# A change to a kernel

A Trainium2 kernel in Tile for eight cores. Each change is traced through the code before it is run; then its result is given, and at the end why.

## The inputs

From the reference program:

~~~python
D_MODEL = 1024
BATCH = 1
SEQ = 512
DEPTH = 2
GRID_W = 64
CTX_LEN = 256
N_MIXERS = 2
N_HEADS = 16
HEAD_DIM = D_MODEL // N_HEADS
NA_KH = 8
NA_KW = 16
SWA_KV_HEADS = 4
SWA_GROUP = N_HEADS // SWA_KV_HEADS
SWA_WINDOW = 128
SWA_BLOCK = 128
D_FF = 4 * D_MODEL
ROPE_BASE = 10000.0
NORM_EPS = 1e-6
NEG_INF = -1e30
N_NA_LAYERS = (DEPTH + 1) // 2
N_SWA_LAYERS = DEPTH // 2
kernel_name = "hybrid_natten_swa_prefix_dit"
_drawn_inputs = setup_float32
def setup_float32(seed: int = 0) -> dict:
    key = jax.random.key(0)
    ks = jax.random.split(key, 24)
    f = jnp.float32
    d = D_MODEL
    kv_w = SWA_KV_HEADS * HEAD_DIM
    def nrm(k, shape, scale):
        return jax.random.normal(k, shape, f) * scale
    return {
        "x": nrm(ks[0], (BATCH, SEQ, d), 1.0),
        "c": nrm(ks[1], (BATCH, d), 1.0),
        "ctx": nrm(ks[2], (BATCH, CTX_LEN, d), 1.0),
        "c_ctx": nrm(ks[3], (d,), 1.0),
        "ada_w": nrm(ks[4], (DEPTH, d, 6 * d), 0.5 * d ** -0.5),
        "ada_b": nrm(ks[5], (DEPTH, 6 * d), 0.02),
        "g_mix": 1.0 + nrm(ks[6], (DEPTH, d), 0.02),
        "g_mlp": 1.0 + nrm(ks[7], (DEPTH, d), 0.02),
        "mlp_w1": nrm(ks[8], (DEPTH, d, D_FF), d ** -0.5),
        "mlp_w2": nrm(ks[9], (DEPTH, D_FF, d), D_FF ** -0.5),
        "na_wqkv": nrm(ks[10], (N_NA_LAYERS, d, 3 * d), d ** -0.5),
        "na_q_gain": 1.0 + nrm(ks[11], (N_NA_LAYERS, HEAD_DIM), 0.02),
        "na_k_gain": 1.0 + nrm(ks[12], (N_NA_LAYERS, HEAD_DIM), 0.02),
        "na_rpb": nrm(ks[13], (N_NA_LAYERS, N_HEADS, 2 * NA_KH - 1, 2 * NA_KW - 1), 0.1),
        "na_wo": nrm(ks[14], (N_NA_LAYERS, d, d), d ** -0.5),
        "swa_wqkv": nrm(ks[15], (N_SWA_LAYERS, d, d + 2 * kv_w), d ** -0.5),
        "swa_q_gain": 1.0 + nrm(ks[16], (N_SWA_LAYERS, HEAD_DIM), 0.02),
        "swa_k_gain": 1.0 + nrm(ks[17], (N_SWA_LAYERS, HEAD_DIM), 0.02),
        "swa_sink": nrm(ks[18], (N_SWA_LAYERS, N_HEADS), 0.5),
        "swa_wo": nrm(ks[19], (N_SWA_LAYERS, d, d), d ** -0.5),
    }
def setup_float32(seed=0):
    import zlib
    import numpy as np
    out = dict(_drawn_inputs(seed))
    spreads = {}
    factors = {'g_mix': 8.0,
     'g_mlp': 4.422,
     'na_q_gain': 8.0,
     'na_k_gain': 8.0,
     'na_rpb': 8.0,
     'swa_q_gain': 8.0,
     'swa_k_gain': 8.0,
     'swa_sink': 8.0}
    for name, (base, spread) in spreads.items():
        noise = np.random.default_rng([zlib.crc32(name.encode()), seed]).standard_normal(out[name].shape)
        drawn = base * np.exp(spread * noise) if base else spread * noise
        out[name] = __import__('jax').numpy.asarray(drawn.astype(out[name].dtype))
    for name, factor in factors.items():
        out[name] = (out[name] * factor).astype(out[name].dtype)
    return out
def setup_inputs():
    return {k: jnp.asarray(v).astype(jnp.bfloat16) for k, v in setup_float32(0).items()}
~~~

## The kernel

This version passes the check below. Parts that the changes do not touch are left out, as marked.

~~~python
import numpy as np
import ml_dtypes
from concourse import mybir
import concourse.bass as bass
BF = mybir.dt.bfloat16
F32 = mybir.dt.float32
FR = mybir.dt.float32r
I32 = mybir.dt.int32
AF = mybir.ActivationFunctionType
ALU = mybir.AluOpType
AX = mybir.AxisListType
G8 = [list(range(8))]
ALL = ("core_a", "core_b", "hbm")
EPS = 1e-6
NEG = -1e30
MAGIC = 1597463007
def input_shard_spec():
    return {
        "c": (None, ALL),
        "c_ctx": (ALL,),
        "ada_w": (None, ALL, None),
        "na_rpb": (None, ALL, None, None),
        "na_wo": (None, None, ALL),
        "swa_wo": (None, None, ALL),
        "swa_sink": (None, ALL),
        "mlp_w1": (None, None, ALL),
        "mlp_w2": (None, ALL, None),
    }
def _consts():
# ... lines 30 to 32 left out
    p = np.arange(128)[::-1]
    ci = (p // 8)[:, None, None]
    m = np.zeros((128, 3, 32, 8), np.float32)
    for t, (c0, k0) in enumerate(((0, 0), (16, 8), (48, 32))):
        c = c0 + ci
        cs = np.clip(c - 8, 0, 48)
        kk = k0 + kc
# ... lines 40 to 56 left out
def kernel(tc, ins, outs):
    nc = tc.nc
    V, S, P, T = nc.vector, nc.scalar, nc.gpsimd, nc.tensor
# ... lines 60 to 65 left out
    with ExitStack() as es:
        ET = mybir.EngineType
        es.enter_context(tc.manual_schedule(engines={ET.PE, ET.Activation, ET.DVE}))
        pool = es.enter_context(tc.sbuf_pool(name="sb", bufs=1))
        work = es.enter_context(tc.sbuf_pool(name="wk", bufs=2))
        psp = es.enter_context(tc.psum_pool(name="ps", bufs=4))
        pss = es.enter_context(tc.psum_pool(name="pS", bufs=2))
        cnt = [0]
        def sb(shape, dt, name=None):
            cnt[0] += 1
            return pool.tile(shape, dt, name=name or f"t{cnt[0]}")
        def wk(shape, dt, tag, bufs=2):
            cnt[0] += 1
            return work.tile(shape, dt, name=f"w{cnt[0]}", tag=tag, bufs=bufs)
        def tg(shape, dt, tag):
            cnt[0] += 1
            return pool.tile(shape, dt, name=f"g{cnt[0]}", tag=tag)
        def ps(shape, dt=F32):
            cnt[0] += 1
            return psp.tile(shape, dt, name=f"p{cnt[0]}", tag="ps")
        def psS(dt=F32):
            cnt[0] += 1
            return pss.tile([128, 1024], dt, name=f"s{cnt[0]}", tag="S")
        narrow = [False]
        def aux():
            return ps([128, 512]) if narrow[0] else psS()
        def after(inst, dep):
            tc.add_manual_dep(inst.ins, dep.ins.name, mybir.DependencyInfo(
                mybir.DependencyClass.Sync, mybir.DependencyReason.DATA), reason="load order")
        def bcast(dst, src, pat, stream, kind="repeat"):
            with tc.collective(replica_groups=G8, shared_outs=[dst], sems=1, stream=stream) as cc:
                (recv,) = cc.sems
                inc = cc.remote_dma_broadcast_einops(dst, src, remote_sem=recv, **{kind: pat})
                return cc.wait_inc(recv, inc, acquire=[dst])
        AGP = "R p f -> S p R f"
# ... lines 101 to 103 left out
        big = sb([128, 512 + 768], BF, "big")
        idb, rev = big[:, 0:128], big[:, 128:256]
        mlo, mup = big[:, 256:384], big[:, 384:512]
        vc = sb([2, 128], BF, "vc")
# ... lines 108 to 125 left out
        def wq_load(m):
            return nc.sync.dma_start(out=wq0[:, :, m * 128:m * 128 + 128],
                                     in_=ins["na_wqkv"][0].rearrange("(k p) f -> p k f", p=128)[:, :, bass.ds(pid * 128 + m * 1024, 128)])
# ... lines 129 to 134 left out
        idr = sb([128, 128], FR, "idr")
        V.tensor_copy(idr[:], idb)
        epst = sb([128, 1], F32, "epst")
        V.memset(epst[:], EPS)
        vps = ps([128, 2], BF)
        T.transpose(vps[:], vc[:], idb[0:2, 0:2])
        sil = sb([128, 2], F32, "sil")
        S.activation(sil[:], vps[:], AF.Silu)
# ... lines 143 to 145 left out
        V.tensor_tensor(s4[:, 2:4], sil[:], s4[:, 0:2], ALU.subtract)
        pm = ps([128, 16, 4])
        for i in range(16):
            T.matmul(pm[:, i, :], adaw0[:, i * 128:i * 128 + 128], s4[:], start=True, stop=True)
# ... lines 150 to 159 left out
        X = sb([128, 2, 272], BF, "X")
# ... lines 161 to 166 left out
        nc.sync.dma_start(out=sinkr[:], in_=ins["swa_sink"][:, :])
        gb = sb([128, 2, 64], BF, "gb")
        nc.sync.dma_start(out=gb[:, 0, :], in_=ins["swa_q_gain"][0, :].partition_broadcast(128))
        nc.sync.dma_start(out=gb[:, 1, :], in_=ins["swa_k_gain"][0, :].partition_broadcast(128))
        rope = sb([128, 2, 4, 64], F32, "rope")
        nc.sync.dma_start(out=rope[:].rearrange("p a b c -> p (a b c)"), in_=rope_d[:, :])
        chain = [p0g, p0g]
        def chained(inst, depth=2):
            after(inst, chain[-depth])
            chain.append(inst)
        chained(nc.sync.dma_start(out=adaw0[:, 2048:4096], in_=ins["ada_w"][0, :, 2048:4096]))
        chained(nc.sync.dma_start(out=adaw0[:, 4096:6144], in_=ins["ada_w"][0, :, 4096:6144]))
        wo, w1, w2 = {}, {}, {}
        def load_layer(i):
            depth = 2 - i
            wo[i] = sb([128, 8, 128], BF)
            w1[i] = sb([128, 8, 512], BF) if i == 0 else tg([128, 8, 512], BF, "whi0")
            w2[i] = sb([128, 4, 1024], BF) if i == 0 else tg([128, 4, 1024], BF, "whi1")
            chained(nc.sync.dma_start(out=wo[i][:], in_=ins["na_wo" if i == 0 else "swa_wo"][0].rearrange("(k p) f -> p k f", p=128)), depth)
            w1v = ins["mlp_w1"][i].rearrange("(k p) f -> p k f", p=128)
            w2v = ins["mlp_w2"][i].rearrange("(k p) f -> p k f", p=128)
            for q in range(2):
                chained(nc.sync.dma_start(out=w1[i][:, q * 4:q * 4 + 4, :], in_=w1v[:, q * 4:q * 4 + 4, :]), depth)
            for q in range(2):
                chained(nc.sync.dma_start(out=w2[i][:, q * 2:q * 2 + 2, :], in_=w2v[:, q * 2:q * 2 + 2, :]), depth)
        load_layer(0)
        uG = {"C": tg([128, 8, 256], BF, "ugC"), "L": tg([128, 8, 512], BF, "ugL")}
        ms0 = {"C": sb([128, 2], F32), "L": sb([128, 4], F32)}
        def x_in(c, key, t0, g, ev):
            pt = psS(BF)
            for e in range(2):
                for j in range(2):
                    T.transpose(pt[:, e * 256 + j * 128:e * 256 + j * 128 + 128], xt[c][:, j, (g * 2 + e) * 128:(g * 2 + e) * 128 + 128], idb)
            dst = uG[key][:, g * 2:g * 2 + 2, t0 * 128:t0 * 128 + 256]
            src = pt[:, 0:512].rearrange("p (e t) -> p e t", e=2)
            if ev is V:
                V.tensor_copy(dst, src)
            else:
                S.copy(dst, src)
        def x_sq(c, key, t0):
            for j in range(2):
                sq = wk([128, 1024], BF, "sq", 1)
                S.activation(sq[:], xt[c][:, j, :], AF.Square, accum_out=ms0[key][:, t0 + j:t0 + j + 1])
        SQ = {}
        def ssq_send(c):
            pq = ps([128, 2])
            for j in range(2):
                T.matmul(pq[:, j:j + 1], SQ[c][:, j * 128:j * 128 + 128], onesc[:], start=True, stop=True)
            def post():
                own_ = sb([128, 2], F32)
                V.tensor_copy(own_[:], pq[:])
                allq = sb([128, 8, 2], F32)
                bcast(allq[:], own_[:], AGP, "q" + c)
                QQ[c] = allq
            return post
        def stats_a(ms, nt, v):
            epsms = sb([128, nt], F32)
            V.tensor_scalar(epsms[:], ms[:], EPS / 1024, EPS * EPS, ALU.mult, ALU.add)
            ln = sb([128, nt], F32)
            S.activation(ln[:], ms[:], AF.Ln, bias=epst[:], scale=1.0 / 1024)
            st2 = sb([128, nt, 2], BF)
            P.memset(st2[:], 0.0)
            S.activation(st2[:, :, v], ln[:], AF.Exp, scale=0.5)
            rstd = sb([128, nt], F32)
            S.activation(rstd[:], ln[:], AF.Exp, scale=-0.5)
            r2 = sb([128, nt], FR)
            S.activation(r2[:], ln[:], AF.Exp, scale=-1.0)
            return dict(nt=nt, rstd=rstd, r2=r2, epsms=epsms, st2=st2)
        def stats_b(st):
            nt = st["nt"]
            pr = aux()
            for j in range(nt):
                T.matmul(pr[0:2, j * 128:j * 128 + 128], st["st2"][:, j, :], idb, start=True, stop=True)
            rows = sb([2, nt * 128], BF)
            st["rows"] = rows
            return lambda: S.copy(rows[:], pr[0:2, 0:nt * 128])
        def st_a(c):
            ms = sb([128, 2], F32)
            V.tensor_reduce(ms[:], QQ[c][:].rearrange("p r j -> p j r"), AX.X, ALU.add)
            ST[c] = stats_a(ms, 2, VV[c])
        def st_b(c):
            return stats_b(ST[c])
        QQ, ST = {}, {}
        VV = {"C": 1, "A": 0, "B": 0}
        sx = {}
        for g in range(4):
            x_in("C", "C", 0, g, V)
        x_sq("C", "C", 0)
        vps = psS(BF)
        T.transpose(vps[:, 0:24], vecA[:], idb[0:24, 0:24])
        vA = sb([128, 24], F32, "vA")
        V.tensor_copy(vA[:], vps[:, 0:24])
        mod0 = sb([128, 2, 8, 2], F32, "mod0")
        V.tensor_reduce(mod0[:].rearrange("p j s v -> p (j s v)"), part0G[:].rearrange("p r f -> p f r"), AX.X, ALU.add)
        V.tensor_tensor(mod0[:], mod0[:], vA[:, 0:16].rearrange("p (j s) -> p j s", j=2).unsqueeze(3).to_broadcast([128, 2, 8, 2]), ALU.add)
        a0 = sb([128, 8, 2], F32, "a0")
        V.scalar_tensor_tensor(a0[:], mod0[:, 1], 1.0, vA[:, 16:24].unsqueeze(2).to_broadcast([128, 8, 2]), ALU.add, ALU.mult)
        sh0 = sb([128, 8, 2], BF, "sh0")
        V.tensor_copy(sh0[:], mod0[:, 0])
        def brow(shG, w, width):
            pb = aux()
            for k in range(8):
                T.matmul(pb[0:2, 0:width], shG[:, k, :], w[:, k, :], start=(k == 0), stop=(k == 7))
            r = sb([2, width], BF)
            return r, lambda: S.copy(r[:], pb[0:2, 0:width])
        def do(f):
            p = f()
            if p:
                p()
        whi, wlo = {}, {}
        def fold(v):
            whi[v] = tg([128, 8, 384], BF, f"whi{v}")
            wlo[v] = tg([128, 8, 256], BF, f"wlo{v}")
            for k in range(8):
                if v == 1 and k % 2 == 0:
                    S.activation(whi[v][:, k, :], wq0[:, k, :], AF.Copy, scale=a0[:, k, v:v + 1])
                else:
                    V.tensor_scalar(whi[v][:, k, :], wq0[:, k, :], a0[:, k, v:v + 1], None, ALU.mult)
        def fold_lo(v):
            for k in range(8):
                V.scalar_tensor_tensor(wlo[v][:, k, :], wq0[:, k, 0:256], a0[:, k, v:v + 1], whi[v][:, k, 0:256], ALU.mult, ALU.subtract)
        fold(1)
        fold_lo(1)
        fold(0)
        own = {}
        def own_mods(layer, adaw, js, stream):
            nm = len(js)
            pmS = aux()
            pm = pmS[:, 0:32 * nm].rearrange("p (s m v) -> p s m v", s=8, m=nm)
            for s in range(8):
# ... lines 297 to 304 left out
        def own_mods2(layer, rec, js):
            vT = vBT[:]
            nm = len(js)
            md = sb([128, nm, 2], F32)
            V.tensor_reduce(md[:].rearrange("p m v -> p (m v)"), rec[:].rearrange("p r f -> p f r"), AX.X, ALU.add)
            V.tensor_tensor(md[:], md[:], vT[:, layer * 6 + js[0]:layer * 6 + js[-1] + 1].unsqueeze(2).to_broadcast([128, nm, 2]), ALU.add)
            for mi, j in enumerate(js):
                own[layer, j] = md[:, mi, :]
        def amul(layer, j, grow):
            a = sb([128, 2], F32)
            V.tensor_scalar(a[:], own[layer, j], 1.0, vBT[:, grow - 24:grow - 23], ALU.add, ALU.mult)
            return a
        def gather_sh(lst, stream):
            n = len(lst)
            s_ = sb([128, n, 2], F32)
            for i, (l, j) in enumerate(lst):
                V.tensor_copy(s_[:, i, :], own[l, j])
            g = sb([128, 8, n * 2], F32)
            bcast(g[:], s_[:].rearrange("p n v -> p (n v)"), AGP, stream)
            return g
        def gather_sh2(g, n):
            res = []
            for i in range(n):
                b = sb([128, 8, 2], BF)
                V.tensor_copy(b[:], g[:, :, i * 2:i * 2 + 2])
                res.append(b)
            return res
        gqk = sb([128, 1], F32, "gqk")
        vBT = sb([128, 18], F32, "vBT")
        def vec_t():
            vps = psS(BF)
            T.transpose(vps[:, 0:18], vec[:], idb[0:18, 0:18])
            V.tensor_copy(vBT[:], vps[:, 0:18])
            V.scalar_tensor_tensor(gqk[:], vBT[:, 16:17], 0.125, vBT[:, 17:18], ALU.mult, ALU.mult)
        def warm(n):
            w = aux()
            for _ in range(n):
                T.matmul(w[:, 0:256], idb, big[:, 0:256], start=True, stop=True)
        QB = {}
        qT = {"C": sb([128, 256], FR, "qTC"), "L": tg([128, 512], FR, "qTL")}
# ... lines 345 to 348 left out
        def qkv0_hi(c, v, tiles, zs, ks):
            for k in ks:
                for z, j in zip(zs, tiles):
                    T.matmul(z[:], uG[c][:, k, j * 128:j * 128 + 128], whi[v][:, k, :], start=(k == 0), stop=False)
        def qkv0_lo(c, v, tiles, zs, ks):
            for k in ks:
                for z, j in zip(zs, tiles):
                    T.matmul(z[:, 0:256], uG[c][:, k, j * 128:j * 128 + 128], wlo[v][:, k, :], start=False, stop=False)
        def qkv0_b(c, zs, tiles):
            st = sx[c]
            for i, j in enumerate(tiles):
                T.matmul(zs[i][:], st["rows"][:, j * 128:j * 128 + 128], b0[:], start=False, stop=True)
        def qkv0_fin(c, zs, tiles, late=False):
            st = sx[c]
            nt = len(tiles)
            ss = wk([128, nt, 4], F32, f"ss{nt}")
            ln = wk([128, nt, 4], F32, f"ln{nt}")
            rq = wk([128, nt * 4], F32, f"rq{nt}")
            for i, j in enumerate(tiles):
                sq = wk([128, 256], F32, "qsq")
                S.activation(sq[:], zs[i][:, 0:256], AF.Square)
                V.tensor_reduce(ss[:, i, :], sq[:].rearrange("p (h d) -> p h d", h=4), AX.X, ALU.add)
            for i, j in enumerate(tiles):
                S.activation(ln[:, i, :], ss[:, i, :], AF.Ln, bias=st["epsms"][:, j:j + 1], scale=1.0 / 64)
            S.activation(rq[:], ln[:].rearrange("p a b -> p (a b)"), AF.Exp, scale=-0.5)
            def post():
                qns = []
                for i, j in enumerate(tiles):
                    qn = wk([128, 256], FR, "qn", 4)
                    qns.append(qn)
                    V.tensor_tensor(qn[:].rearrange("p (h d) -> p h d", h=4), zs[i][:, 0:256].rearrange("p (h d) -> p h d", h=4),
                                    rq[:, i * 4:i * 4 + 4].unsqueeze(2).to_broadcast([128, 4, 64]), ALU.mult)
                for i, j in enumerate(tiles):
                    S.activation(Vt[c, j][:], zs[i][:, 256:384], AF.Copy, scale=st["rstd"][:, j:j + 1])
                QB["q"] = qns
                return qns
            return post if late else post()
        def qkv0_tr(c, qns, tiles):
            pt = aux()
            for i, qn in enumerate(qns):
                T.matmul(pt[:, i * 128:i * 128 + 128], qn[:, 0:128], idr[:], start=True, stop=True)
                T.matmul(pt[:, 256 + i * 128:384 + i * 128], qn[:, 128:256], idr[:], start=True, stop=True)
            tok = slice(tiles[0] * 128, tiles[0] * 128 + 256)
            def post():
                S.activation(qT[c][:, tok], pt[:, 0:256], AF.Copy, scale=gqk[:])
                V.tensor_copy(kT[c][:, tok], pt[:, 256:512])
            return post
        ucnt = [0]
        class Unit:
            def __init__(self, smm, n, vts, po, hh, post, o=0):
                self.o = o
                self.smm, self.n, self.vts, self.po, self.hh, self.post = smm, n, vts, po, hh, post
                self.i = ucnt[0]
                ucnt[0] += 1
            def s(self):
                self.sp = psS()
                self.smm(self.sp)
            def mx(self):
                self.nm = wk([128, 1], F32, "nm", 4)
                V.reduce_max(self.nm[:], self.sp[:, self.o:self.o + self.n], AX.X, negate=True)
                self.pr = wk([128, 641], BF, "pr", 3)
                self.l = wk([128, 1], F32, "l", 4)
                S.activation(self.pr[:, 0:self.n], self.sp[:, self.o:self.o + self.n], AF.Exp, bias=self.nm[:], accum_out=self.l[:])
            def norm(self):
                w = len(self.vts) * 128
                V.reciprocal(self.l[:], self.l[:])
                self.pn = wk([128, 640], BF, "pn", 3)
                V.tensor_scalar(self.pn[:, 0:w], self.pr[:, 0:w], self.l[:], None, ALU.mult)
            def tr(self):
                w = len(self.vts) * 128
                tp = ps([128, w], BF)
                for t in range(len(self.vts)):
                    T.transpose(tp[:, t * 128:t * 128 + 128], self.pn[:, t * 128:t * 128 + 128], idb)
                self.PT = wk([128, 640], BF, "PT", 4)
                if self.i % 4:
                    S.copy(self.PT[:, 0:w], tp[:])
                else:
                    V.tensor_copy(self.PT[:, 0:w], tp[:])
            def pv(self):
                hh = self.hh
                if hh == 0:
                    self.po.append(ps([128, 128]))
                po = self.po[0]
                for t, vt in enumerate(self.vts):
                    T.matmul(po[hh * 64:hh * 64 + 64, :], vt, self.PT[:, t * 128:t * 128 + 128], start=(t == 0), stop=(t == len(self.vts) - 1))
        def run_units(us, fills, lag):
# ... lines 435 to 455 left out
            for p in later:
                p()
            narrow[0] = False
        oT = {c: sb([128, 256], BF, "oT" + c) for c in "CAB"}
        oG = {}
        def ag_o(c):
            oG[c] = tg([128, 8, 256], BF, "re" + c)
            bcast(oG[c][:], oT[c][:], AGP, c)
        def ev_o(c, b, last):
            def f(po):
                V.tensor_copy(oT[c][:, b * 128:b * 128 + 128], po[:])
                if last:
                    ag_o(c)
            return f
        def units_ctx():
            us = []
            for b in range(2):
                po = []
                for hh in range(2):
                    hs = slice(hh * 64, hh * 64 + 64)
                    def smm(sp, hs=hs, b=b):
                        T.matmul(sp[:, 0:256], qT["C"][hs, b * 128:b * 128 + 128], kT["C"][hs, :], start=True, stop=True)
                    us.append(Unit(smm, 256, [Vt["C", j][:, hs] for j in range(2)], po, hh, ev_o("C", b, b == 1) if hh else None))
            return us
        def units_lat():
            us = []
            for b in range(4):
# ... lines 483 to 485 left out
                for hh in range(2):
                    hs = slice(hh * 64, hh * 64 + 64)
                    def smm(sp, hs=hs, b=b, hh=hh, w0=w0):
                        q = qT["L"][hs, b * 128:b * 128 + 128]
                        T.matmul(sp[:, 0:256], rev, Bt[:, hh, (0, 1, 1, 2)[b], :], start=True, stop=False)
                        T.matmul(sp[:, 0:256], q, kT["L"][hs, w0:w0 + 256], start=False, stop=True)
                        T.matmul(sp[:, 256:512], q, kT["C"][hs, :], start=True, stop=True)
                    us.append(Unit(smm, 512, [t[:, hs] for t in (*vl, Vt["C", 0], Vt["C", 1])], po, hh,
                                   ev_o("AB"[b // 2], b % 2, b % 2 == 1) if hh else None))
            return us
        warm(10)
        zC = [ps([128, 384]) for _ in range(2)]
        qkv0_hi("C", 1, (0, 1), zC, range(8))
        for g in range(4):
# ... lines 500 to 505 left out
        fold_lo(0)
        zA = [ps([128, 384]) for _ in range(2)]
        for g in range(4):
            qkv0_hi("L", 0, (0, 1), zA, (2 * g, 2 * g + 1))
# ... lines 510 to 520 left out
        vec_t()
        zB = [ps([128, 384]) for _ in range(2)]
        HB = lambda ks: qkv0_hi("L", 0, (2, 3), zB, ks)
        LB = lambda ks: (lambda: qkv0_lo("L", 0, (2, 3), zB, ks))
# ... lines 525 to 532 left out
        def fin_b():
            qkv0_b("L", zB, (2, 3))
            return qkv0_fin("L", zB, (2, 3), True)
        def tr_b():
            do(lambda: qkv0_tr("L", QB["q"], (2, 3)))
            for i, s_ in enumerate((64, 192, 320)):
                a, b = s_ // 128, s_ // 128 + 1
                P.tensor_copy(Vs[i][0:64, :], Vt["L", a][64:128, :])
                P.tensor_copy(Vs[i][64:128, :], Vt["L", b][0:64, :])
        def mods_0():
            QB["rec"] = own_mods(0, adaw0, [2, 3, 4, 5], "m")
# ... lines 544 to 550 left out
        def mods0_a():
            own_mods2(0, QB["rec"], [2, 3, 4, 5])
            a_mlp0[0] = amul(0, 4, 38)
            g0[0] = gather_sh([(0, 3)], "m")
        def mods0_b():
            sh_m0[0] = gather_sh2(g0[0], 1)[0]
        hin = {"C": xTo["C"][:], "A": xTo["L"][:, 0:256], "B": xTo["L"][:, 256:512]}
        H, HID, PART, REC, T2 = {}, {}, {}, {}, {}
        def put_u(c, u):
            g = tg([128, 8, 256], BF, "ug" + c)
            bcast(g[:], u[:], AGP, c)
            uG[c] = g
        def put_sq(c, hn):
            SQ[c] = wk([128, 256], BF, "sqs", 3)
            S.activation(SQ[c][:], hn, AF.Square)
        def send_u(c, hn, a, v):
            u = tg([128, 256], BF, "us" + c)
            S.activation(u[:], hn, AF.Copy, scale=a[:, v:v + 1])
            put_u(c, u)
            put_sq(c, hn)
        GA = {}
        def wo_u(c, layer, a):
            v = VV[c]
            if layer not in GA:
                GA[layer] = sb([128, 2], F32)
                V.tensor_tensor(GA[layer][:], own[layer, 2], a[:], ALU.mult)
            ha = wk([128, 256], F32, "ha")
            S.activation(ha[:], hin[c], AF.Copy, scale=a[:, v:v + 1])
            py = ps([128, 256])
            for r in range(8):
                T.matmul(py[:], wo[layer][:, r, :], oG[c][:, r, :], start=(r == 0), stop=(r == 7))
            def post():
                u = tg([128, 256], BF, "us" + c)
                V.scalar_tensor_tensor(u[:], py[:], GA[layer][:, v:v + 1], ha[:], ALU.mult, ALU.add)
                put_u(c, u)
                hn = sb([128, 256], F32)
                V.scalar_tensor_tensor(hn[:], py[:], own[layer, 2][:, v:v + 1], hin[c], ALU.mult, ALU.add)
                H[c] = hn
                put_sq(c, hn[:])
            return post
        PZ = {}
        def mlp1_k(c, layer, ms):
            for m in ms:
                if m % 2 == 0:
                    PZ[c] = ps([128, 512])
                pz = PZ[c, m] = PZ[c][:, m % 2 * 256:m % 2 * 256 + 256]
                ms_ = slice(m * 128, m * 128 + 128)
                for k in range(8):
                    T.matmul(pz, w1[layer][:, k, ms_], uG[c][:, k, :], start=(k == 0 and m % 2 == 0), stop=False)
        def mlp1_b(c, layer, brows, ms):
            if c not in HID or HID[c][1] != layer:
                HID[c] = (tg([128, 4, 256], BF, "hi" + c), layer)
            hid = HID[c][0]
            for m in ms:
                T.matmul(PZ[c, m], brows[:, m * 128:m * 128 + 128], ST[c]["rows"][:], start=False, stop=(m % 2 == 1))
            def post():
                for m in ms:
                    rl = wk([128, 256], F32, "rl", 3)
                    S.activation(rl[:], PZ[c, m], AF.Relu)
                    V.tensor_tensor(hid[:, m, :], rl[:], rl[:], ALU.mult)
            return post
        def mlp1(c, layer, brows, ms):
            mlp1_k(c, layer, ms)
            return mlp1_b(c, layer, brows, ms)
        def mlp2(c, layer, s2s):
            hid = HID[c][0]
            if 0 in s2s:
                PART[c] = tg([128, 8, 256], BF, "ug" + c)
            part = PART[c]
            for s2 in s2s:
                pz = ps([128, 512])
                for e in range(2):
                    s_ = s2 * 2 + e
                    for m in range(4):
                        T.matmul(pz[:, e * 256:e * 256 + 256], w2[layer][:, m, s_ * 128:s_ * 128 + 128], hid[:, m, :], start=(m == 0), stop=(m == 3))
                dst = part[:, s2 * 2:s2 * 2 + 2, :].rearrange("p s f -> p (s f)")
                if s2 % 2:
                    V.tensor_copy(dst, pz[:])
                else:
                    S.copy(dst, pz[:])
        def a2a(c, layer):
            rec = tg([128, 8, 256], BF, "re" + c)
            bcast(rec[:], PART[c][:], A2AP, c, kind="rearrange")
            REC[c] = rec
            pr2 = psS()
            for j in range(2):
                T.matmul(pr2[:, j * 128:j * 128 + 128], ST[c]["r2"][:, j:j + 1].to_broadcast([128, 128]), idr[:], start=True, stop=True)
            t2 = tg([128, 256], F32, "t2" + c)
            S.activation(t2[:], pr2[:, 0:256], AF.Copy, scale=own[layer, 5][:, VV[c]:VV[c] + 1])
            T2[c] = t2
        def red_mm(c):
            py = ps([128, 256])
            for r in range(8):
                T.matmul(py[:], idb, REC[c][:, r, :], start=(r == 0), stop=(r == 7))
            return py
        def red(c):
            py = red_mm(c)
            tmp = wk([128, 256], F32, "rt", 3)
            V.tensor_tensor(tmp[:], py[:], T2[c][:], ALU.mult)
            return tmp
        bm = {}
        def bm0():
            bm[0], cp = brow(sh_m0[0], w1[0], 512)
            return cp
        mods_0()
        run_units(units_ctx() + units_lat(), {
            0: [LB(range(8)), lambda: do(lambda: qkv0_tr("L", qnA, (0, 1))), lambda: warm(12)],
            1: [fin_b, lambda: warm(5)],
            2: [lambda: warm(4)],
            3: [tr_b, lambda: warm(4)],
            4: [mods0_a, lambda: warm(4)],
            5: [lambda: warm(4)],
            6: [lambda: warm(4)],
            7: [mods0_b, lambda: wo_u("C", 0, a_mlp0[0])],
            8: [bm0],
            9: [lambda: ssq_send("C"), lambda: warm(4)],
            10: [lambda: mlp1_k("C", 0, (0,))],
            11: [lambda: st_a("C"), lambda: mlp1_k("C", 0, (1,))],
            12: [lambda: do(lambda: wo_u("A", 0, a_mlp0[0])), lambda: st_b("C")],
            13: [lambda: mlp1_b("C", 0, bm[0], (0, 1)), lambda: mlp1("C", 0, bm[0], (2, 3))],
        }, 2)
        a_mlp0 = a_mlp0[0]
        adaw1 = tg([128, 6144], BF, "adaw")
        wq1 = tg([128, 8, 256], BF, "wlo1")
        for q in range(3):
            chained(nc.sync.dma_start(out=adaw1[:, q * 2048:q * 2048 + 2048], in_=ins["ada_w"][1, :, q * 2048:q * 2048 + 2048]), 1)
        wv = ins["swa_wqkv"][0].rearrange("(k p) f -> p k f", p=128)
        chained(nc.sync.dma_start(out=wq1[:, :, 0:128], in_=wv[:, :, bass.ds(pid * 128, 128)]), 1)
        nc.sync.dma_start(out=wq1[:, :, 128:192], in_=wv[:, :, bass.ds((pid // 2) * 64 + 1024, 64)])
        nc.sync.dma_start(out=wq1[:, :, 192:256], in_=wv[:, :, bass.ds((pid // 2) * 64 + 1280, 64)])
        load_layer(1)
        do(lambda: wo_u("B", 0, a_mlp0))
        mlp2("C", 0, (0, 1))
        do(lambda: ssq_send("A"))
        mlp2("C", 0, (2, 3))
        a2a("C", 0)
        st_a("A")
        mlp1_k("A", 0, (0,))
        do(lambda: st_b("A"))
        mlp1_k("A", 0, (1,))
        do(lambda: mlp1_b("A", 0, bm[0], (0, 1)))
        do(lambda: ssq_send("B"))
        do(lambda: mlp1("A", 0, bm[0], (2, 3)))
        gbq = sb([128, 2, 64], F32, "gbq")
        P.tensor_scalar(gbq[:, 0, :], gb[:, 0, :], 0.125, None, ALU.mult)
        P.tensor_copy(gbq[:, 1, :], gb[:, 1, :])
        rA = sb([128, 4, 3, 64], F32, "rA")
        rB = sb([128, 4, 3, 64], F32, "rB")
        gsw = gbq[:].rearrange("p g (a s f) -> p g a s f", a=2, s=2)
        for j in range(4):
            for h_ in range(3):
                P.tensor_tensor(rA[:, j, h_], gbq[:, h_ // 2], rope[:, 0, j], ALU.mult)
                for s_ in range(2):
                    P.tensor_tensor(rB[:, j, h_].rearrange("p (a s f) -> p a s f", a=2, s=2)[:, :, s_, :],
                                    gsw[:, h_ // 2, :, 1 - s_, :],
                                    rope[:, 1, j].rearrange("p (a s f) -> p a s f", a=2, s=2)[:, :, s_, :], ALU.mult)
        h1 = sb([128, 512], F32, "h1")
        h1v = h1[:].rearrange("p (r c) -> p r c", r=8)
        def h_next(c, ci):
            ha = wk([128, 256], F32, "ha")
            S.activation(ha[:], H[c][:], AF.Copy, scale=a_mix1[:, 0:1])
            t2a = wk([128, 256], F32, "t2a")
            S.activation(t2a[:], T2[c][:], AF.Copy, scale=a_mix1[:, 0:1])
            py = red_mm(c)
            tu = wk([128, 256], F32, "rt", 3)
            V.tensor_tensor(tu[:], py[:], t2a[:], ALU.mult)
            u = tg([128, 256], BF, "us" + c)
            V.tensor_tensor(u[:], tu[:], ha[:], ALU.add)
            g = tg([128, 8, 256], BF, "ug" + c)
            bcast(g[:], u[:], AGP, c)
            uG[c] = g
            t_ = wk([128, 256], F32, "rt", 3)
            V.tensor_tensor(t_[:], py[:], T2[c][:], ALU.mult)
            hn = wk([128, 256], F32, "hn1")
            V.tensor_tensor(hn[:], t_[:], H[c][:], ALU.add)
            SQ[c] = wk([128, 256], BF, "sqs", 3)
            S.activation(SQ[c][:], hn[:], AF.Square)
            P.tensor_copy(h1v[:, :, ci * 32:ci * 32 + 32], hn[:].rearrange("p (c r) -> p r c", r=8))
        rec1 = own_mods(1, adaw1, [0, 1, 2, 3, 4, 5], "m")
        st_a("B")
        mlp2("A", 0, (0, 1))
        tC = red("C")
        hC = sb([128, 256], F32, "hC1")
        V.tensor_tensor(hC[:], tC[:], H["C"][:], ALU.add)
        mlp2("A", 0, (2, 3))
        a2a("A", 0)
        mlp1_k("B", 0, (0,))
        do(lambda: st_b("B"))
        mlp1_k("B", 0, (1,))
        do(lambda: mlp1_b("B", 0, bm[0], (0, 1)))
        own_mods2(1, rec1, [0, 1, 2, 3, 4, 5])
        a_mix1 = amul(1, 1, 37)
        a_mlp1 = amul(1, 4, 39)
        g1 = gather_sh([(1, 0), (1, 3)], "m")
        send_u("C", hC[:], a_mix1, 1)
        do(lambda: mlp1("B", 0, bm[0], (2, 3)))
        do(lambda: ssq_send("C"))
        h_next("A", 0)
        mlp2("B", 0, (0, 1))
        st_a("C")
        do(lambda: ssq_send("A"))
        mlp2("B", 0, (2, 3))
        a2a("B", 0)
        sh_q1, sh_m1 = gather_sh2(g1, 2)
        q1T = tg([128, 512], FR, "qTL")
        k1T = tg([128, 512], FR, "kTL")
        v1T = sb([64, 512], BF, "v1T")
        kcT = tg([128, 256], FR, "kTC")
        V1 = sb([128, 4, 64], BF, "V1")
        Vc = [sb([128, 64], BF) for _ in range(2)]
        ZC, FC = [], {}
        def qkv1c_k():
            for j in range(2):
                z = ps([128, 128])
                ZC.append(z)
                tok = slice(j * 128, j * 128 + 128)
                for k in range(8):
                    T.matmul(z[:], uG["C"][:, k, tok], wq1[:, k, 128:256], start=(k == 0), stop=False)
        def qkv1c_b():
            for j in range(2):
                T.matmul(ZC[j][:], ST["C"]["rows"][:, j * 128:j * 128 + 128], b_q1[:, 128:256], start=False, stop=True)
        def qkv1c_fin():
            stC = ST["C"]
            ssc = wk([128, 2], F32, "ssc")
            rq = wk([128, 2], F32, "rqc")
            for j in range(2):
                sq = wk([128, 64], F32, "csq")
                S.activation(sq[:], ZC[j][:, 0:64], AF.Square, accum_out=ssc[:, j:j + 1])
            for j in range(2):
                S.activation(ssc[:, j:j + 1], ssc[:, j:j + 1], AF.Ln, bias=stC["epsms"][:, j:j + 1], scale=1.0 / 64)
            S.activation(rq[:], ssc[:], AF.Exp, scale=-0.5)
            for j in range(2):
                S.activation(Vc[j][:], ZC[j][:, 64:128], AF.Copy, scale=stC["rstd"][:, j:j + 1])
            kns = []
            for j in range(2):
                kn = wk([128, 2, 64], FR, "kn")
                V.scalar_tensor_tensor(kn[:], ZC[j][:, 0:64].unsqueeze(1).to_broadcast([128, 2, 64]), rq[:, j:j + 1],
                                       gbq[:, 1, :].unsqueeze(1).to_broadcast([128, 2, 64]), ALU.mult, ALU.mult)
                kns.append(kn)
            FC["kn"] = kns
        def qkv1c_tr():
            pt = psS()
            for j in range(2):
                T.matmul(pt[:, j * 128:j * 128 + 128], FC["kn"][j][:].rearrange("p a d -> p (a d)"), idr[:], start=True, stop=True)
            return lambda: V.tensor_copy(kcT[:], pt[:, 0:256])
        ZS, FQ = {}, {}
        def qkv1_mm(c, js=(0, 1)):
            ZS.setdefault(c, [])
            for j in js:
                z = ps([128, 256])
                ZS[c].append(z)
                tok = slice(j * 128, j * 128 + 128)
                for k in range(8):
                    T.matmul(z[:], uG[c][:, k, tok], wq1[:, k, :], start=(k == 0), stop=False)
        def qkv1_rot(c, ci):
            st, zs = ST[c], ZS[c]
            ss = wk([128, 2, 3], F32, "ss1")
            ln = wk([128, 2, 3], F32, "ln1")
            rq = wk([128, 6], F32, "rq1")
            sw = lambda ap, s_: ap.rearrange("p (ha s f) -> p ha s f", s=2, f=16)[:, :, s_, :]
            t1s = []
            for j in range(2):
                T.matmul(zs[j][:], st["rows"][:, j * 128:j * 128 + 128], b_q1[:], start=False, stop=True)
            def squares(j):
                for h_ in range(3):
                    sq = wk([128, 64], F32, "qsq1", 3)
                    S.activation(sq[:], zs[j][:, h_ * 64:h_ * 64 + 64], AF.Square, accum_out=ss[:, j, h_:h_ + 1])
            def rotate(j):
                t1 = wk([128, 192], F32, "rt1", 4)
                t2 = wk([128, 192], F32, "rt2", 4)
                jj = ci * 2 + j
                V.tensor_tensor(t1[:], zs[j][:, 0:192], rA[:, jj].rearrange("p h d -> p (h d)"), ALU.mult)
                for s_ in range(2):
                    V.tensor_tensor(sw(t2[:], s_), sw(zs[j][:, 0:192], 1 - s_), sw(rB[:, jj].rearrange("p h d -> p (h d)"), s_), ALU.mult)
                V.tensor_tensor(t1[:], t1[:], t2[:], ALU.add)
                t1s.append(t1)
            squares(1)
            rotate(0)
            squares(0)
            rotate(1)
            for j in (1, 0):
                S.activation(ln[:, j, :], ss[:, j, :], AF.Ln, bias=st["epsms"][:, j:j + 1], scale=1.0 / 64)
            S.activation(rq[:], ln[:].rearrange("p a b -> p (a b)"), AF.Exp, scale=-0.5)
            FQ[c] = (t1s, rq)
        def qkv1_norm(c):
            st, zs = ST[c], ZS[c]
            t1s, rq = FQ[c]
            qks = [wk([128, 4, 64], FR, "qk1", 4) for _ in range(2)]
            t3 = lambda j: t1s[j][:].rearrange("p (h d) -> p h d", h=3)
            V.tensor_tensor(qks[0][:, 0:2], t3(0)[:, 0:2], rq[:, 0:2].unsqueeze(2).to_broadcast([128, 2, 64]), ALU.mult)
            for h_ in range(2):
                S.activation(qks[1][:, h_], t3(1)[:, h_], AF.Copy, scale=rq[:, 3 + h_:4 + h_])
            V.tensor_scalar(qks[0][:, 2:4], t3(0)[:, 2:3].to_broadcast([128, 2, 64]), rq[:, 2:3], None, ALU.mult)
            V.tensor_scalar(qks[1][:, 2:4], t3(1)[:, 2:3].to_broadcast([128, 2, 64]), rq[:, 5:6], None, ALU.mult)
            vvs = []
            for j in range(2):
                vv = wk([128, 64], BF, "vv", 4)
                S.activation(vv[:], zs[j][:, 192:256], AF.Copy, scale=st["rstd"][:, j:j + 1])
                vvs.append(vv)
            FQ[c] = (qks, vvs)
        def qkv1_tr(c, ci, pt, pv_):
            qks, vvs = FQ[c]
            for j in range(2):
                qkf = qks[j][:].rearrange("p a d -> p (a d)")
                T.matmul(pt[:, j * 128:j * 128 + 128], qkf[:, 0:128], idr[:], start=True, stop=True)
                T.matmul(pt[:, 256 + j * 128:256 + j * 128 + 128], qkf[:, 128:256], idr[:], start=True, stop=True)
                T.transpose(pv_[0:64, j * 128:j * 128 + 128], vvs[j][:], idb)
            nat = lambda ap: ap.rearrange("p (r c) -> p r c", r=8)[:, :, ci * 32:ci * 32 + 32]
            src = lambda ap: ap.rearrange("p (c r) -> p r c", r=8)
            def post():
                S.copy(nat(q1T[:]), src(pt[:, 0:256]))
                V.tensor_copy(nat(k1T[:]), src(pt[:, 256:512]))
                S.copy(nat(v1T[:]), src(pv_[0:64, 0:256]))
            return post
        qkv1c_k()
        b_q1, cp = brow(sh_q1, wq1, 256)
        cp()
        do(lambda: st_b("C"))
        qkv1_mm("A")
        qkv1c_b()
        qkv1c_fin()
        st_a("A")
        do(lambda: st_b("A"))
        do(qkv1c_tr)
        h_next("B", 1)
        warm(12)
        do(lambda: ssq_send("B"))
        qkv1_rot("A", 0)
        st_a("B")
        qkv1_norm("A")
        warm(10)
        qkv1_mm("B", (0,))
        do(lambda: st_b("B"))
        qkv1_mm("B", (1,))
        do(lambda: qkv1_tr("A", 0, ps([128, 512]), ps([128, 256], BF)))
        qkv1_rot("B", 1)
        qkv1_norm("B")
        warm(18)
        do(lambda: qkv1_tr("B", 1, psS(), ps([128, 256], BF)))
        warm(8)
        def v_nat():
            pt = ps([128, 4, 64], BF)
            for t in range(4):
                T.transpose(pt[:, t, :], v1T[:, t * 128:t * 128 + 128], idb[0:64, 0:64])
            return lambda: V.tensor_copy(V1[:], pt[:])
        hin = {"A": h1[:, 0:256], "B": h1[:, 256:512]}
        oT = {"A": sb([128, 256], BF, "o1A"), "B": sb([128, 256], BF, "o1B")}
        def units1(js):
            us = []
            for j in js:
                lo, hi = max(0, j - 1), min(3, j + 1)
                w = (hi - lo + 1) * 128
                po = []
                for hh in range(2):
                    hs = slice(hh * 64, hh * 64 + 64)
                    def smm(sp, hs=hs, j=j, hh=hh, lo=lo, hi=hi, w=w):
                        q = q1T[hs, j * 128:j * 128 + 128]
                        o = 512 - w
                        T.matmul(sp[:, o:512], q, k1T[hs, lo * 128:hi * 128 + 128], start=True, stop=False)
                        if j > 0:
                            T.matmul(sp[:, o:o + 128], idb, mlo, start=False, stop=(j == 3))
                        if j < 3:
                            T.matmul(sp[:, 384:512], idb, mup, start=False, stop=True)
                        T.matmul(sp[:, 512:768], q, kcT[hs, :], start=True, stop=True)
                        T.matmul(sp[:, 768:769], onesr[:], sinkr[:, hh:hh + 1], start=True, stop=True)
                    vts = [V1[:, t, :] for t in range(lo, hi + 1)] + [Vc[0][:], Vc[1][:]]
                    us.append(Unit(smm, w + 257, vts, po, hh, ev_o("AB"[j // 2], j % 2, j % 2 == 1) if hh else None, 512 - w))
            return us
        def bm1():
            bm[1], cp = brow(sh_m1, w1[1], 512)
            return cp
        run_units(units1((0, 1, 2, 3)), {
            0: [v_nat, lambda: warm(14)],
            1: [lambda: warm(5)],
            2: [lambda: warm(3)],
            3: [lambda: warm(3)],
            4: [lambda: warm(3)],
            5: [lambda: warm(3)],
            6: [lambda: warm(3)],
            7: [lambda: do(lambda: wo_u("A", 1, a_mlp1))],
            8: [lambda: do(lambda: ssq_send("A")), bm1],
        }, 2)
        b_m1 = bm[1]
        mlp1_k("A", 1, (0, 1, 2))
        st_a("A")
        do(lambda: st_b("A"))
        do(lambda: wo_u("B", 1, a_mlp1))
# ... lines 938 to 941 left out
        mlp2("A", 1, (0, 1))
        st_a("B")
        mlp2("A", 1, (2, 3))
        a2a("A", 1)
# ... lines 946 to 949 left out
        do(lambda: mlp1("B", 1, b_m1, (2, 3)))
        def final(c, ci):
            t_ = red(c)
            hf = sb([128, 256], BF)
            V.tensor_tensor(hf[:], t_[:], H[c][:], ALU.add)
            pt = ps([128, 256], BF)
            for j in range(2):
                T.transpose(pt[:, j * 128:j * 128 + 128], hf[:, j * 128:j * 128 + 128], idb)
            fin = sb([128, 2, 128], BF)
            V.tensor_copy(fin[:].rearrange("p j f -> p (j f)"), pt[:])
            fg = tg([128, 2, 8, 128], BF, ("wlo0", "ugC")[ci])
            bcast(fg[:], fin[:], "R p j f -> S p j R f", c)
            nc.sync.dma_start(out=out[0, ci * 256:ci * 256 + 256, :].rearrange("(j p) f -> p j f", p=128),
                              in_=fg[:].rearrange("p j r f -> p j (r f)"))
        mlp2("B", 1, (0, 1))
# ... lines 965 to 969 left out
~~~

## The check

Each version is built for the chip and then run in the instruction-level simulator with its race detector on. The run must end, and the outputs must be finite and agree with the reference within bounds. A version can fail by a data race, a semaphore race, a deadlock, NaN or inf, wrong values, a read of memory that it has not written, or a refusal by the build. The simulator fills memory that was never written with NaN and refuses most reads of bytes that still belong to an earlier tile. Tile gives a tile its slot at its first write; tiles of one tag take their slots in the order in which the code first writes them, while other ready work may be reordered; a deadlock over slots is found when the kernel is built.

## Change 1, to the kernel above

~~~diff
--- before.py
+++ after.py
@@ -706,11 +706,15 @@
                                     rope[:, 1, j].rearrange("p (a s f) -> p a s f", a=2, s=2)[:, :, s_, :], ALU.mult)
         h1 = sb([128, 512], F32, "h1")
         h1v = h1[:].rearrange("p (r c) -> p r c", r=8)
-        def h_next(c, ci):
+        HP = {}
+        def h_pre(c):
             ha = wk([128, 256], F32, "ha")
             S.activation(ha[:], H[c][:], AF.Copy, scale=a_mix1[:, 0:1])
             t2a = wk([128, 256], F32, "t2a")
             S.activation(t2a[:], T2[c][:], AF.Copy, scale=a_mix1[:, 0:1])
+            HP[c] = ha, t2a
+        def h_next(c, ci):
+            ha, t2a = HP[c]
             py = red_mm(c)
             tu = wk([128, 256], F32, "rt", 3)
             V.tensor_tensor(tu[:], py[:], t2a[:], ALU.mult)
@@ -745,6 +749,7 @@
         send_u("C", hC[:], a_mix1, 1)
         do(lambda: mlp1("B", 0, bm[0], (2, 3)))
         do(lambda: ssq_send("C"))
+        h_pre("A")
         h_next("A", 0)
         mlp2("B", 0, (0, 1))
         st_a("C")
@@ -781,6 +786,9 @@
             S.activation(rq[:], ssc[:], AF.Exp, scale=-0.5)
             for j in range(2):
                 S.activation(Vc[j][:], ZC[j][:, 64:128], AF.Copy, scale=stC["rstd"][:, j:j + 1])
+            FC["rq"] = rq
+        def qkv1c_fin2():
+            rq = FC["rq"]
             kns = []
             for j in range(2):
                 kn = wk([128, 2, 64], FR, "kn")
@@ -868,19 +876,21 @@
         do(lambda: st_b("C"))
         qkv1_mm("A")
         qkv1c_b()
+        h_pre("B")
+        st_a("A")
         qkv1c_fin()
-        st_a("A")
+        h_next("B", 1)
         do(lambda: st_b("A"))
-        do(qkv1c_tr)
-        h_next("B", 1)
-        warm(12)
+        warm(8)
         do(lambda: ssq_send("B"))
         qkv1_rot("A", 0)
+        qkv1c_fin2()
+        qkv1_norm("A")
         st_a("B")
-        qkv1_norm("A")
-        warm(10)
+        warm(8)
         qkv1_mm("B", (0,))
         do(lambda: st_b("B"))
+        do(qkv1c_tr)
         qkv1_mm("B", (1,))
         do(lambda: qkv1_tr("A", 0, ps([128, 512]), ps([128, 256], BF)))
         qkv1_rot("B", 1)
~~~

### Trace

1. The hunks in order.
 - Hunk 1 splits `h_next`. The new `h_pre(c)` makes `ha` (tag "ha") and `t2a` (tag "t2a") on ScalarE and stores them in `HP[c]`; `h_next` picks them up.
 - Hunk 2 calls `h_pre("A")` directly before `h_next("A", 0)`.
 - Hunk 3 splits `qkv1c_fin`. The squares, Ln, Exp and `Vc` copies stay, `rq` goes into `FC["rq"]`, and the new `qkv1c_fin2` makes the two `kn` tiles (tag "kn") from `ZC[j]` in PSUM.
 - Hunk 4 reorders the calls. `h_pre("B")` and `st_a("A")` come ahead of `qkv1c_fin`, and `h_next("B", 1)` follows that directly. `qkv1c_fin2` comes after `qkv1_rot("A", 0)`, `qkv1c_tr` moves between the two `qkv1_mm("B", ...)` calls, and the warm counts become 8 and 8. The PSUM tags touched are "ps" and "S".

2. Hunk 1: are the names that `h_pre` reads bound in time? It reads `H[c]`, `T2[c]` and `a_mix1`. `a_mix1 = amul(1, 1, 37)` is executed before `send_u("C", hC[:], a_mix1, 1)`, and `h_pre("A")` is called after that. `H["B"]` comes from `wo_u("B", 0, a_mlp0)` and `T2["B"]` from `a2a("B", 0)`, both earlier than `h_pre("B")`. `HP` is created at the definition. Every name is bound before use.

3. Could tags "ha" and "t2a" run out of slots? Each has 2. "ha" is written by `wo_u` C, A, B, then `h_pre` A, then `h_pre` B, then layer 1's `wo_u`. The A tile of `h_pre` is consumed in `h_next("A", 0)` before `h_pre("B")`, and the B tile in `h_next("B", 1)` before the next `wo_u`. At most one tile from these two calls is live at a time, so neither tag blocks.

4. Hunk 2: ScalarE and VectorE receive the same instructions for A, in the same order as before, since `h_pre("A")` immediately precedes `h_next("A", 0)`. Nothing changes there.

5. Hunk 3: the operands of `kn`. `V.scalar_tensor_tensor(kn[:], ZC[j][:, 0:64].unsqueeze(1).to_broadcast([128, 2, 64]), rq[:, j:j + 1], gbq[...])` has one PSUM tensor input and one SBUF tensor input. The Trainium skill's PSUM page allows VectorE at most one tensor input from PSUM, so the form is legal. `FC["rq"]` is set in `qkv1c_fin` before it is read. Tag "rqc" has 2 slots and gets no further tile in between. What matters is that the last reader of `ZC[j]` now sits in `qkv1c_fin2`.

6. Hunk 4: the slots of tag "ps". The pool is `tc.psum_pool(name="ps", bufs=4)` and every `ps(...)` uses tag "ps". Counting from `qkv1c_k()`:
 - `ZC[0]` and `ZC[1]`: two slots, first written by the matmuls of `qkv1c_k`.
 - `brow` and `st_b("C")` call `aux()`. `narrow[0]` is set False at the printed end of `run_units`, so they use tag "S" and take no "ps" slot.
 - `qkv1_mm("A")` uses the default js (0, 1): `ZS["A"][0]` and `ZS["A"][1]`, two more slots. All four are taken.
 - `qkv1c_b()` accumulates into `ZC` and allocates nothing.
 - `h_pre("B")`, `st_a("A")` and `qkv1c_fin()` allocate no PSUM.
 - `h_next("B", 1)` calls `red_mm("B")`, and its `py = ps([128, 256])` is the fifth "ps" tile.

7. Which of the four is released by then? `ZS["A"][0]` and `[1]` are still to be read in `qkv1_rot("A", 0)` (squares, rotations) and `qkv1_norm("A")` (`vv` from `zs[j][:, 192:256]`), both after `h_next("B", 1)`. `ZC[0]` and `ZC[1]` have had their ScalarE reads in `qkv1c_fin`, but the VectorE read for `kn` is in `qkv1c_fin2()`, called after `h_next("B", 1)`, `st_b("A")`, `ssq_send("B")` and `qkv1_rot("A", 0)`. A slot is released only after all accessors of its tile, so none of the four is free.

8. Can the `kn` instruction run ahead on VectorE and free `ZC[0]`? The kernel enters `tc.manual_schedule(engines={ET.PE, ET.Activation, ET.DVE})`, so VectorE is kept in code order, and the Trainium skill's PSUM page calls its queue strict FIFO. Within `h_next` the first VectorE instruction is `V.tensor_tensor(tu[:], py[:], t2a[:], ALU.mult)`. In code order it stands ahead of `kn`, and it needs `py`.

9. The cycle is then:
 - the first matmul into `py` (r=0) needs a "ps" slot;
 - the earliest candidate, `ZC[0]`, is released by the `kn` instruction for j=0;
 - that instruction stands on VectorE behind `tu`;
 - `tu` waits for the last matmul (r=7) into `py`.

 The `ZS["A"]` slots give no way out. Their readers begin in `qkv1_rot("A", 0)`, whose bias matmuls `T.matmul(zs[j][:], st["rows"]...)` stand on TensorE behind the `py` matmuls, and TensorE is under manual order as well.

10. Does the older order confirm the count? There `qkv1c_fin()` held the `kn` instructions and preceded `h_next("B", 1)`, so `ZC[0]` was free for `py` and `ZC[1]` for `pq` in `ssq_send("B")`. Four slots were exactly enough, with `ZS["A"]` holding the other two. The move takes away both at once.

11. The rest of hunk 4, briefly. `qkv1c_tr` uses `psS()` and reads `FC["kn"]`, set earlier by `qkv1c_fin2`. `kcT` is written before `run_units(units1(...))` reads it. `rows` of A still comes from `st_b("A")` before `qkv1_rot("A", 0)`. The `warm` calls use tag "S" through `aux()`. No second fault appears in these places. The omitted lines inside `run_units` allocate nothing between `qkv1c_k` and `h_next("B", 1)`, because neither call to it falls in that range.

12. Weighing: the slot cycle of step 9 follows from four live "ps" tiles and the fixed engine orders, so it holds on every schedule. Allocation happens while building, so the builder should find that `py` can never receive a slot and report a deadlock before any value is computed. No earlier fault was found in hunks 1 to 3.

Verdict before the run: it deadlocks (chance of passing: 3 in 100).

### Result

The version deadlocked.

~~~text
concourse.bass_interp.DeadlockException: Deadlock detected!
Tile p408_1795 (needed by I-1796, InstMatmult from kernel.py::644) is waiting for a slot of tag 'ps' of pool 'ps' (bufs=4); all of that tag's slots are held by p388_1713, p389_1722, p394_1747, p395_1756.
If the tiles on a line above must be live at the same time, raise bufs= for their tag or give some of them another tag.
Core 0, ins I-1797, InstMatmult from kernel.py::644 deadlocked waiting for instruction I-1796, InstMatmult from kernel.py::644 to start in instruction I-1797
Core 0, ins I-1798, InstMatmult from kernel.py::644 deadlocked waiting for instruction I-1797, InstMatmult from kernel.py::644 to start in instruction I-1798
Core 0, ins I-1805, InstTensorTensor from kernel.py::720 deadlocked waiting for instruction I-1803, InstMatmult from kernel.py::644 to complete in instruction I-1805
Core 0, ins I-1807, InstTensorTensor from kernel.py::722 deadlocked waiting for instruction I-1805, InstTensorTensor from kernel.py::720 to complete in instruction I-1807
Core 0, ins I-1811, InstRemoteDMABroadcastHostgenTriggerAnt from kernel.py::98 deadlocked waiting for instr
~~~

## Trying a fix

Steps 7 to 9 found this fault. p388 and p389 are ZC, p394 and p395 are ZS["A"], p408 is py; I-1805 at line 720 is tu. The repair must release ZC without kn, so ScalarE saves its key columns in SBUF first. The message's last line is cut.

~~~diff
--- before.py
+++ after.py
@@ -788,4 +788,9 @@
                 S.activation(Vc[j][:], ZC[j][:, 64:128], AF.Copy, scale=stC["rstd"][:, j:j + 1])
             FC["rq"] = rq
+            FC["kz"] = []
+            for j in range(2):
+                kz = wk([128, 64], F32, "csq")
+                S.copy(kz[:], ZC[j][:, 0:64])
+                FC["kz"].append(kz)
         def qkv1c_fin2():
             rq = FC["rq"]
@@ -793,5 +798,5 @@
             for j in range(2):
                 kn = wk([128, 2, 64], FR, "kn")
-                V.scalar_tensor_tensor(kn[:], ZC[j][:, 0:64].unsqueeze(1).to_broadcast([128, 2, 64]), rq[:, j:j + 1],
+                V.scalar_tensor_tensor(kn[:], FC["kz"][j][:].unsqueeze(1).to_broadcast([128, 2, 64]), rq[:, j:j + 1],
                                        gbq[:, 1, :].unsqueeze(1).to_broadcast([128, 2, 64]), ALU.mult, ALU.mult)
                 kns.append(kn)
~~~

All reads of ZC now end in qkv1c_fin, ahead of h_next on ScalarE, so py and then pq get the two slots while ZS["A"] keeps the others. Tag "csq" keeps two slots and its size, and the two squares there have no reader, so SBUF does not grow. The copies stay in F32, so kn keeps its values. The remaining risk is a second fault in the reordered calls, which the slot count does not show. Chance of passing: 90 in 100.

The patched version passed the check.

The pass confirms that releasing `ZC` in `qkv1c_fin` ends the deadlock with `kn` still deferred; the patched version was not run on a chip. The patch cures the fault for the check and adds two ScalarE copies. "The repair must release ZC without kn" is too strong: `py` could take a slot of tag "S" instead, though `pq` of `ssq_send("B")` would then need one too.

## Why change 1 failed

A slot is held until the last accessor of its tile, and `tc.manual_schedule` fixes the order on PE, Activation and DVE. When every slot of its tag is held, a new tile therefore deadlocks if each instruction that could free one stands behind a writer or reader of the new tile, or waits for an instruction that does. The slot rule comes from the tool, the order from the code. Before the change, `kn` stood inside `qkv1c_fin`, ahead of `h_next("B", 1)`.

On a chip. The build stops while the instructions are being ordered, so no program exists and nothing reaches a chip.

The trace in hindsight. The forecast was right, by the right cause. Steps 6 to 9 decided it, and they hold. Step 10's remark that the move "takes away both at once" also covers `pq` of `ssq_send("B")`, which stands ahead of `qkv1c_fin2` as well; that second wait was not run on its own. The patched version frees both `ZC` slots before `py` and `pq` are made. Step 11 needs nothing from the left-out lines of `run_units`, since both of its calls are printed and neither lies in that range.

To carry over. When a change delays the last read of a PSUM tile or moves an allocation ahead of such a read, under manual engine order, list the live tiles of that tag at each new allocation and compare with `bufs`; if none is free, see whether some freeing instruction can run without waiting, directly or through others, for a writer or reader of the new tile.
